# Transformer block: adaptive norm, gated delta rule, softmax attention, gated projections

A Trainium2 kernel in Tile, and a series of changes to it. Each change is traced through the code, then its result is given.

The kernel records every operation through `Machine.record`, which collects dependencies by tile name, partition range and column mask, and `schedule` then orders the operations by rank and stage boost before `issue` emits them. Buffers come from `mem`, which makes the tiles of a tag once and hands them out in rotation, and PSUM comes from `bank`, which rotates two "g", three "d" and three "m" banks. Large products use a high and a low float32r part of each operand and three matmuls each. Two branches, a two-chunk delta-rule recurrence on the "d" banks and eight-head attention on the "m" banks, write the two halves of `obh` and `obl`. The last stages project both halves, mix them with tanh gates, apply the output product and its norm, and add the input.

## The kernel

This version passes the check below.

~~~python
from contextlib import ExitStack
import numpy as np
import concourse.bass as bass
import concourse.tile as tile
from concourse import mybir
from concourse._compat import with_exitstack
F32 = mybir.dt.float32
F32R = mybir.dt.float32r
AF = mybir.ActivationFunctionType
ALU = mybir.AluOpType
AX = mybir.AxisListType
PSUM = bass.MemoryType.PSUM
DRAM = bass.MemoryType.DRAM
P = 128
D = 1024
S = 256
KT = D // P
NT = S // P
H = 4
MH = 8
MD = 64
EPS = 1e-6
BA0 = 2048
MQ0, MK0, MV0, MZ0 = 2056, 2568, 3080, 3592
MG0 = 4104
SCALE = MD ** -0.5
PSI_C, PSI_B1, PSI_B2, PSI_GP, PSI_CW, PSI_GD, PSI_AL, PSI_DT, PSI_N = 0, 8, 16, 24, 32, 80, 81, 89, 97
C_U, C_M, C_BD, C_L16, C_AM, C_E, C_N = 0, 128, 256, 320, 384, 768, 784
BIG = 1e30
class Machine:
    PARTS = ("PE", "ACT", "DVE", "POOL", "SP")
    HOP = 210.0
    TABLES = {AF.Silu: 1, AF.Sqrt: 2, AF.Exp: 3, AF.Tanh: 3}
    TABLE_LOAD = 1300.0
    WINDOW = 3413.0
    BOOST = dict(gram=10900, rec=9400, norm=900, quad=4500, gemm=-7100, gate=6100)
    def __init__(self, nc):
        self.engines = dict(zip(self.PARTS, (nc.tensor, nc.scalar, nc.vector, nc.gpsimd, nc.sync)))
        self.ops = []
        self.past = {}
        self.stage("start")
    def stage(self, name):
        self.name, self.boost = name, self.BOOST.get(name, 0.0)
    def engine(self, part):
        return _Engine(self, part)
    @staticmethod
    def region(ap):
        dims = list(ap.ap)
        if ap.space == DRAM:
            return ap.name, 0, 1, 1
        row, parts = dims[0]
        mask = 1
        for stride, size in reversed(dims[1:]):
            if stride:
                m = mask
                for i in range(1, size):
                    mask |= m << (i * stride)
        return ap.name, ap.offset // row, ap.offset // row + parts, mask << (ap.offset % row)
    def depend(self, op, ap, write, whole_bank):
        name, p0, p1, mask = self.region(ap)
        if name.startswith(("in_", "out_")):
            return
        bank = ap.space == PSUM
        if whole_bank:
            p0, p1, mask = 0, P, (1 << 512) - 1
        kept = []
        for o, q0, q1, m, w in self.past.get(name, ()):
            hit = q0 < p1 and p0 < q1 and m & mask
            cross = bank and (op["part"] == "PE") != (o["part"] == "PE")
            if o is not op and (w or write) and (hit or cross):
                op["deps"][o["n"]] = (o, "data" if w and hit else op["deps"].get(o["n"], (0, "anti"))[1])
            if not (write and p0 <= q0 and q1 <= p1 and not m & ~mask):
                kept.append((o, q0, q1, m, w))
        kept.append((op, p0, p1, mask, write))
        self.past[name] = kept
    def record(self, part, method, args, kw):
        op = dict(n=len(self.ops), part=part, method=method, args=args, kw=kw, deps={}, boost=self.boost, stage=self.name)
        out = kw.get("out", args[0] if args else None)
        outs = [a for a in (out, kw.get("accum_out")) if a is not None]
        ins = [a for a in list(args) + list(kw.values()) if isinstance(a, bass.AP) and not any(a is o for o in outs)]
        for a in ins:
            self.depend(op, a, False, False)
        for a in outs:
            self.depend(op, a, True, part == "PE" and kw.get("start", False))
        op["table"] = next((self.TABLES[a] for a in args if part == "ACT" and type(a) is AF and a in self.TABLES), 0)
        op["cost"], op["late"] = self.price(part, method, out, ins, kw)
        op["heat"] = 0.5 if part == "PE" and min(list(ins[0].ap)[0][1], list(out.ap)[0][1]) <= 64 else 1.0
        self.ops.append(op)
        return op
    @staticmethod
    def behind(op, others):
        for o in others:
            op["deps"].setdefault(o["n"], (o, "order"))
    @staticmethod
    def price(part, method, out, ins, kw):
        def free(ap):
            n = 1
            for _, size in list(ap.ap)[1:]:
                n *= size
            return n
        n = free(out)
        psum = any(a.space == PSUM for a in [out, *ins])
        if method == "dma_start":
            held = n * 4 * list(out.ap)[0][1] / 360.0
            return (50.0, 1900.0 + held) if part == "ACT" else (held, 1900.0)
        if part == "PE":
            if method == "transpose":
                return 108.0, 60.0
            if ins[0].dtype == F32R:
                return max(n / 2.4 + 2, 55.0), 60.0
            return (max(n * 4 / 2.4 + 4, 214.0) if free(ins[0]) > 64 else max(n * 2 / 2.4, 84.0)), 60.0
        if part == "ACT":
            held = sum(isinstance(kw.get(a), bass.AP) for a in ("bias", "scale", "accum_out"))
            return n * 0.833 + (50 if psum else 94) + 93 * held, 0.0
        if part == "DVE":
            if method == "reciprocal":
                return n * 6.2 + 80, 127.0
            if method == "scalar_tensor_tensor":
                return (n + 123) / 0.96, 127.0
            if method == "tensor_tensor_reduce":
                return (n + 66) / 0.96 + 60 * sum(isinstance(kw[a], bass.AP) for a in ("scale", "scalar")), 127.0
            single = method == "tensor_copy" or method.startswith("tensor_scalar")
            return ((n / 2 if single and not psum else n) + 66) / 0.96, 127.0
        return n * 1.8 + 60, 60.0
    def wait(self, o, u, kind):
        if kind == "order":
            return 0.0
        if o["part"] == u["part"] and o["method"] != "dma_start":
            return 0.0 if kind == "anti" or o["part"] == "PE" else o["late"]
        return self.HOP + (o["late"] if kind == "data" or o["part"] == "PE" or o["method"] == "dma_start" else 0.0)
    def schedule(self):
        ops = self.ops
        users = [[] for _ in ops]
        for op in ops:
            for d, kind in op["deps"].values():
                users[d["n"]].append((op, kind))
        for op in reversed(ops):
            op["rank"] = op["cost"] + max((u["rank"] + self.wait(op, u, kind) for u, kind in users[op["n"]]), default=0.0)
        free = dict.fromkeys(self.PARTS, 600.0)
        table = 0
        window, busy, slow = 0, 0.0, 2
        left = [len(op["deps"]) for op in ops]
        ready = {p: [] for p in self.PARTS}
        for op in ops:
            op["from"] = 0.0
            if not left[op["n"]]:
                ready[op["part"]].append(op)
        for _ in ops:
            best = None
            for p in self.PARTS:
                if ready[p]:
                    t = max(free[p], min(o["from"] for o in ready[p]))
                    if best is None or t < best[0]:
                        best = (t, p)
            t, p = best
            o = max((o for o in ready[p] if o["from"] <= t), key=lambda o: (o["rank"] + o["boost"], -o["n"]))
            ready[p].remove(o)
            if o["table"] and o["table"] != table:
                t = max(t, free[p] + self.TABLE_LOAD)
                table = o["table"]
            held = o["cost"]
            if p == "PE":
                while t >= (window + 1) * self.WINDOW:
                    u = min(busy, self.WINDOW) / self.WINDOW
                    slow = 1 if u > (0.5 if slow == 1 else 0.85) else 2
                    busy = 0.0
                    window += 1
                held *= slow
                busy += held * o["heat"]
            o["t"] = t
            free[p] = t + held
            for u, kind in users[o["n"]]:
                u["from"] = max(u["from"], t + held + self.wait(o, u, kind))
                left[u["n"]] -= 1
                if not left[u["n"]]:
                    ready[u["part"]].append(u)
        return sorted(ops, key=lambda o: (o["t"], o["n"]))
    def issue(self):
        for o in self.schedule():
            o["ins"] = getattr(self.engines[o["part"]], o["method"])(*o["args"], **o["kw"])
class _Engine:
    def __init__(self, machine, part):
        self.machine, self.part = machine, part
    def __getattr__(self, method):
        return lambda *args, **kw: self.machine.record(self.part, method, args, kw)
@with_exitstack
def block_kernel(ctx: ExitStack, tc: tile.TileContext, I, out):
    nc = tc.nc
    M = Machine(nc)
    T, A, V, G, DQ = (M.engine(p) for p in Machine.PARTS)
    add, sub, mul = ALU.add, ALU.subtract, ALU.mult
    pool = ctx.enter_context(tc.tile_pool(name="sb", bufs=1))
    ps = ctx.enter_context(tc.tile_pool(name="ps", bufs=1, space=PSUM))
    dram = ctx.enter_context(tc.tile_pool(name="dram", bufs=1, space=DRAM))
    ctx.enter_context(tc.manual_schedule())
    sizes = dict(raw=1024, whi=1024, wlo=1024, wss=1024, x8=2048, xT=2048, vT=1024, mq=1024, mk=1024, mv=1024, X=1024, DT=1024, AT=1024)
    sizes.update(r8=1024, bt=512, vs=512, S1=512, cv=256, jk=128, gw=128, ob=512, obm=256, sms=384, pex=384, tl=512)
    counts = dict(raw=4, whi=4, wlo=4, wss=4, cv=6, jk=2, gw=2, ob=1, obm=2, sms=3, pex=4, tl=3)
    places, turn = {}, {}
    def mem(shape, name, dtype=F32, tag=None):
        n = 1
        for d in shape[1:]:
            n *= d
        tag = tag or name
        if tag not in places:
            places[tag] = [pool.tile([P, sizes.get(tag, n)], dtype, name=f"{tag}_{i}") for i in range(counts.get(tag, 1))]
            turn[tag] = 0
        t = places[tag][turn[tag] % len(places[tag])]
        turn[tag] += 1
        v = t[: shape[0], :n]
        if len(shape) > 2:
            names = "abcd"[: len(shape) - 1]
            v = v.rearrange(f"p ({' '.join(names)}) -> p {' '.join(names)}", **dict(zip(names[1:], shape[2:])))
        return v
    banks = {tag: [ps.tile([P, 512], F32, name=f"bank_{tag}{i}") for i in range(n)] for tag, n in (("g", 2), ("d", 3), ("m", 3))}
    def bank(tag, name):
        n = turn[tag] = turn.get(tag, -1) + 1
        return banks[tag][n % len(banks[tag])]
    def mm(o, l, r, first, last=True):
        return T.matmul(o, l, r, start=first, stop=last, skip_group_check=True)
    def tok(t):
        return slice(t * P, (t + 1) * P)
    def v4(ap):
        return ap.rearrange("p (h c) -> p h c", h=H)
    def v2(ap):
        return ap.rearrange("p (i c) -> p i c", i=2)
    loads = []
    def load(dst, src):
        op = DQ.dma_start(dst, src)
        M.behind(op, loads[-1:])
        loads.append(op)
    def raw(name, i):
        src = I[name][i]
        t = mem([P, src.shape[-1]], f"r_{name}{i}", tag="raw")
        load(t, src)
        return t
    def split(t, name):
        hi = mem(list(t.shape), f"h_{name}", F32R, tag="whi")
        lo = mem(list(t.shape), f"l_{name}", F32R, tag="wlo")
        A.copy(hi, t)
        V.tensor_sub(lo, t, hi)
        return hi, lo
    pr = mem([P, PSI_N + P], "pr")
    load(pr, I["small"])
    ident = pr[:, PSI_N : PSI_N + P]
    xa = mem([P, NT, D], "xa", tag="x8")
    xs = [xa[:, t] for t in range(NT)]
    for t in range(NT):
        load(xs[t], I["x"][tok(t)])
    wss, w1 = {}, {}
    def load_k(k):
        for i in range(2):
            wss[2 * k + i] = mem([P, D], f"wss{2 * k + i}", tag="wss")
            load(wss[2 * k + i], I["wss"][2 * k + i])
        w1[k] = [raw("w1", 2 * k + i) for i in range(2)]
    load_k(0)
    wba = mem([P, KT, 8], "wba")
    load(wba, I["wba"])
    ones = mem([P, P], "ones")
    G.memset(ones, 1.0)
    sc = mem([P, KT], "sc")
    first = A.activation(sc, pr[:, PSI_C : PSI_C + 8], AF.Silu)
    st = mem([P, 4], "st")
    dummy = mem([P, 1], "dummy")
    M.behind(A.activation(dummy, ones[:, 0:1], AF.Sqrt), [first])
    warm = bank("m", "warm")
    for n in range(5):
        mm(warm[:, 0:P], ones, ones, True)
    scb = mem([P, D], "scb", tag="AT")
    for i in range(2):
        b = bank("g", f"scb{i}")
        for j in range(4):
            r = 4 * i + j
            mm(b[:, tok(j)], sc[:, r : r + 1].to_broadcast([P, P]), ident, j == 0)
        A.copy(scb[:, i * 512 : i * 512 + 512], b)
    M.stage("x")
    xT = mem([P, KT, S], "xT", tag="xT")
    xb = [bank(tag, f"xb{q}") for q, tag in enumerate(("d", "d", "d", "m"))]
    for t in range(NT):
        sq = mem([P, D], f"sq{t}", tag=("X", "DT")[t])
        if t == 1:
            A.activation(sq, xs[t], AF.Square, accum_out=st[:, t : t + 1])
        else:
            V.tensor_tensor_reduce(out=sq, in0=xs[t], in1=xs[t], scale=1.0, scalar=0.0, op0=mul, op1=add, accum_out=st[:, t : t + 1])
        r = st[:, 2 + t : 3 + t]
        V.tensor_scalar(r, st[:, t : t + 1], 1.0 / D, EPS, op0=mul, op1=add)
        A.activation(r, r, AF.Sqrt)
        V.reciprocal(r, r)
        dg = mem([P, P], f"dg{t}", tag="gw")
        V.tensor_scalar_mul(dg, ident, r)
        for k in range(KT):
            mm(xb[k // 2][:, (k % 2) * S + t * P : (k % 2) * S + (t + 1) * P], xs[t][:, tok(k)], dg, t == 0 and k % 2 == 0)
    A.copy(xT[:, 1], xb[0][:, S : 2 * S])
    for q in range(1, 4):
        A.copy(xT[:, 2 * q : 2 * q + 2], v2(xb[q]))
    acc1 = [bank(tag, f"acc{n}") for n, tag in enumerate(("g", "g", "m", "m", "d", "d", "d", "m"))]
    hhi = [mem([P, S], f"hhi{i}", F32R, tag=f"hhi{i}") for i in range(KT)]
    hlo = [mem([P, S], f"hlo{i}", F32R, tag=f"hlo{i}") for i in range(KT)]
    ab = mem([P, KT, 2], "ab")
    wbs = mem([P, KT, 2, 8], "wbs", F32R)
    M.stage("ada")
    b2g = mem([P, KT], "b2g")
    V.tensor_scalar_add(b2g, pr[:, PSI_B2 : PSI_B2 + 8], 1.0)
    V.tensor_mul(b2g, b2g, pr[:, PSI_GP : PSI_GP + 8])
    def ada(k):
        gp, b1 = pr[:, PSI_GP + k : PSI_GP + k + 1], pr[:, PSI_B1 + k : PSI_B1 + k + 1]
        for part in range(2):
            w = wss[2 * k + part]
            V.tensor_tensor_reduce(
                out=w, in0=w, in1=scb, scale=gp if part else 1.0, scalar=b2g[:, k : k + 1] if part else b1,
                op0=mul, op1=add, accum_out=ab[:, k, part : part + 1],
            )
    def h_ops(k):
        hf = mem([P, S], f"hf{k}", tag="cv")
        A.activation(hf, xT[:, k] if k else xb[0][:, 0:S], AF.Identity, bias=ab[:, k, 0:1], scale=ab[:, k, 1:2])
        A.copy(hhi[k], hf)
        V.tensor_sub(hlo[k], hf, hhi[k])
    def phase1(k, parts):
        for j in range(16):
            whi, wlo = parts[j // 8]
            c = tok(j % 8)
            a = acc1[j // 2][:, (j % 2) * S : (j % 2 + 1) * S]
            mm(a, whi[:, c], hhi[k], k == 0 and j % 2 == 0, False)
            mm(a, whi[:, c], hlo[k], False, False)
            mm(a, wlo[:, c], hhi[k], False, k == KT - 1)
    for k in range(KT):
        if k > 0:
            load_k(k)
        ada(k)
        h_ops(k)
        phase1(k, [split(w1[k][i], f"w{k}{i}") for i in range(2)])
    A.copy(wbs[:, :, 0], wba)
    V.tensor_sub(wbs[:, :, 1], wba, wbs[:, :, 0])
    M.stage("rest")
    cst = mem([P, C_N], "cst")
    load(cst, I["cst"])
    U = cst[:, C_U : C_U + P]
    MNEG = cst[:, C_M : C_M + P]
    BD = cst[:, C_BD : C_BD + 64]
    L16 = cst[:, C_L16 : C_L16 + 64]
    AM = cst[:, C_AM : C_AM + 384]
    E16 = cst[:, C_E : C_E + 16]
    kq = mem([P, H, 2, S], "kq", tag="xT")
    vT = mem([P, H, S], "vT", tag="vT")
    mqT = mem([P, 4, S], "mqT", tag="mq")
    mkT = mem([P, 4, S], "mkT", tag="mk")
    mv = mem([P, NT, 512], "mv", tag="mv")
    szd = mem([P, H, S], "szd")
    szm = mem([P, H, S], "szm")
    gts = [mem([P, 2, 2, S], f"gts{i}", tag="wss") for i in range(4)]
    def ev_act(dst, fn, scale=1.0):
        return lambda b: A.activation(dst, v2(b), fn, scale=scale)
    silus = []
    def ev_silu(dst):
        return lambda b: silus.append(A.activation(dst, v2(b), AF.Silu))
    jobs = [ev_silu(szd[:, 0:2]), ev_silu(szd[:, 2:4]), ev_silu(szm[:, 0:2]), ev_silu(szm[:, 2:4])]
    jobs += [ev_act(mkT[:, 0:2], AF.Copy), ev_act(mkT[:, 2:4], AF.Copy)]
    jobs += [ev_act(mv[:, :, 0:256], AF.Copy), ev_act(mv[:, :, 256:512], AF.Copy)]
    jobs += [ev_act(gts[m // 2][:, m % 2], AF.Tanh, 0.5) for m in range(8)]
    gate = []
    order = []
    def gate_part(k):
        t = raw("wg", k)
        if k == 0:
            gate.append(mem([P, D], "acg", tag="vT"))
            V.tensor_scalar_mul(gate[0], t, sc[:, 0:1])
        else:
            V.scalar_tensor_tensor(gate[0], t, sc[:, k : k + 1], gate[0], op0=mul, op1=add)
    def gemm(i):
        b = bank("g", f"g{i}")
        for j in range(2):
            whi, wlo = split(raw("w2", 2 * i + j), f"w2{i}{j}")
            for k in range(KT):
                if i in (6, 7):
                    kk, t = 4 * j + k // 2, k % 2
                    c = slice((k // 2) * 256, (k // 2 + 1) * 256)
                    o, h, l = b[:, t * 256 : (t + 1) * 256], hhi[kk][:, tok(t)], hlo[kk][:, tok(t)]
                    op = mm(o, h, whi[:, c], kk == 0 and t == 0, False)
                    mm(o, l, whi[:, c], False, False)
                    last = mm(o, h, wlo[:, c], False, kk == KT - 1)
                else:
                    o = b[:, j * S : (j + 1) * S]
                    op = mm(o, whi[:, tok(k)], hhi[k], j == 0 and k == 0, False)
                    mm(o, whi[:, tok(k)], hlo[k], False, False)
                    last = mm(o, wlo[:, tok(k)], hhi[k], False, k == KT - 1)
                M.behind(op, order[-1:])
                order.append(last)
        jobs[i](b)
    M.stage("conv")
    for i in range(2):
        A.copy(mqT[:, 2 * i : 2 * i + 2], v2(acc1[i]))
    pb = bank("g", "pb")
    for k in range(KT):
        w = wbs[:, k].rearrange("p n c -> p (n c)")
        mm(pb[0:16, 0:S], w, hhi[k], k == 0, False)
        mm(pb[0:16, 0:S], w, hlo[k], False, k == KT - 1)
    lb = mem([16, S], "lb")
    A.copy(lb, pb[0:16, 0:S])
    cvs = {}
    def conv_src(j):
        return acc1[2 + j // 2][:, (j % 2) * S : (j % 2 + 1) * S]
    def conv_tap(j, i):
        return pr[:, PSI_CW + j * 4 + i : PSI_CW + j * 4 + i + 1]
    def conv0(n):
        for j in (2 * n, 2 * n + 1):
            cvs[j] = mem([P, S], f"cv{j}", tag="cv")
            A.activation(cvs[j], conv_src(j), AF.Copy, scale=conv_tap(j, 3))
    def conv1(n):
        for i in (2, 1, 0):
            d = 3 - i
            for j in (2 * n, 2 * n + 1):
                V.scalar_tensor_tensor(cvs[j][:, d:S], conv_src(j)[:, 0 : S - d], conv_tap(j, i), cvs[j][:, d:S], op0=mul, op1=add)
    def conv2(n):
        for j in (2 * n, 2 * n + 1):
            dst = kq[:, j, 0] if j < 4 else (kq[:, j - 4, 1] if j < 8 else vT[:, j - 8])
            silus.append(A.activation(dst, cvs[j], AF.Silu))
    for n in range(6):
        conv0(n)
        conv1(n)
        conv2(n)
    M.stage("gemm")
    for i in range(16):
        gemm(i)
    M.stage("prep")
    pl = bank("d", "pl")
    for t in range(NT):
        T.transpose(pl[:, 16 * t : 16 * t + 16], lb[:, tok(t)], ident[0:16, 0:16])
    lg = mem([P, 2, NT, H], "lg")
    lgt = lg.rearrange("p n t h -> p t n h")
    plv = pl[:, 0:32].rearrange("p (t n b h) -> p t n b h", t=2, n=2, b=2)
    V.tensor_copy(lgt, plv[:, :, 0])
    V.tensor_add(lgt, lgt, plv[:, :, 1])
    sm = mem([P, 13, 8], "sm")
    beta, z, w, q8, g8, gc, eng, sk, rk, b2, kd, rq, _ = (sm[:, i] for i in range(13))
    lga, lgb = lg[:, 1].rearrange("p t h -> p (t h)"), lg[:, 0].rearrange("p t h -> p (t h)")
    V.tensor_add(lga, lga, pr[:, PSI_DT : PSI_DT + 8])
    lgf = lg.rearrange("p n t h -> p (n t h)")
    ex = mem([P, 32], "ex")
    V.scalar_tensor_tensor(ex[:, 0:16], lgf, -1.0, lgf, op0=mul, op1=ALU.min)
    V.tensor_scalar_min(ex[:, 16:24], lgb, 0.0)
    V.tensor_copy(ex[:, 24:32], pr[:, PSI_AL : PSI_AL + 8])
    M.stage("norm")
    ss = mem([P, 2, 8], "ss")
    ktok = mem([P, H, P], "ktok")
    for n in range(2):
        for t in range(NT):
            pt = bank("d", f"kt{n}{t}")
            for h in range(H):
                T.transpose(pt[:, tok(h)], kq[:, h, n, tok(t)], ident)
            if n == 0 and t == 0:
                V.tensor_copy(ktok, v4(pt))
            for h in range(H):
                jk = mem([P, P], f"jk{n}{t}{h}", tag="jk")
                A.activation(jk, pt[:, tok(h)], AF.Square, accum_out=ss[:, n, 4 * t + h : 4 * t + h + 1])
    V.tensor_scalar_add(ss, ss, EPS)
    root = A.activation(ss, ss, AF.Sqrt)
    M.behind(root, silus)
    M.behind(A.activation(ex, ex, AF.Exp), [root])
    V.tensor_copy(sk, ss[:, 0])
    V.reciprocal(ss, ss)
    V.tensor_copy(rk, ss[:, 0])
    V.tensor_scalar_mul(rq, ss[:, 1], P ** -0.5)
    r8 = mem([P, 8, P], "r8", tag="r8")
    for t in range(NT):
        pt = bank("d", f"vt{t}")
        for h in range(H):
            T.transpose(pt[:, tok(h)], vT[:, h, tok(t)], ident)
        V.tensor_tensor(r8[:, 4 * t : 4 * t + 4], v4(pt), sk[:, 4 * t : 4 * t + 4].unsqueeze(2).to_broadcast([P, H, P]), mul)
    M.stage("att")
    obh = mem([P, 2, H, S], "obh", F32R)
    obl = mem([P, 2, H, S], "obl", F32R)
    halves = (slice(0, 64), slice(64, 128))
    rs = mem([P, MH, 2], "rs")
    mx = mem([P, MH, 2], "mx")
    cut = ((0, slice(0, 128)), (1, slice(128, 384)))
    pex = {}
    def scores(h):
        pp = halves[h % 2]
        s_ = bank("m", f"s{h}")
        mm(s_[:, 0:128], mqT[pp, h // 2, 0:P], mkT[pp, h // 2, 0:P], True)
        mm(s_[:, 128:384], mqT[pp, h // 2, P:S], mkT[pp, h // 2, :], False)
        sms = mem([P, 384], f"sms{h}", tag="sms")
        for t, c in cut:
            V.tensor_tensor_reduce(out=sms[:, c], in0=s_[:, c], in1=AM[:, c], scale=1.0, scalar=-3e38, op0=add, op1=ALU.max, accum_out=mx[:, h, t : t + 1])
        V.tensor_scalar_mul(mx[:, h], mx[:, h], -SCALE)
        e = mem([P, 384], f"pex{h}", tag="pex")
        for t, c in cut:
            ex_ = A.activation(e[:, c], sms[:, c], AF.Exp, bias=mx[:, h, t : t + 1], scale=SCALE, accum_out=rs[:, h, t : t + 1])
            M.behind(ex_, [root])
        V.reciprocal(rs[:, h], rs[:, h])
        for t, c in cut:
            V.tensor_scalar_mul(e[:, c], e[:, c], rs[:, h, t : t + 1])
        pex[h] = e
    def values(pair):
        pts = []
        for h in (2 * pair, 2 * pair + 1):
            pt = bank("m", f"pt{h}")
            for i in range(3):
                T.transpose(pt[:, tok(i)], pex[h][:, tok(i)], ident)
            pT = mem([P, 384], f"pT{h}", tag="sms")
            A.copy(pT, pt[:, 0:384])
            pts.append(pT)
        o = bank("m", f"po_m{pair}")
        for i in range(2):
            vc = slice((2 * pair + i) * MD, (2 * pair + i + 1) * MD)
            mm(o[halves[i], 0:S], mv[:, 0, vc], pts[i][:, 0:S], True, False)
        for i in range(2):
            vc = slice((2 * pair + i) * MD, (2 * pair + i + 1) * MD)
            mm(o[halves[i], P:S], mv[:, 1, vc], pts[i][:, S : S + P], False, True)
        obm = mem([P, S], f"obm{pair}", tag="obm")
        V.tensor_mul(obm, o[:, 0:S], szm[:, pair])
        A.copy(obh[:, 1, pair], obm)
        V.tensor_sub(obl[:, 1, pair], obm, obh[:, 1, pair])
    scores(0)
    scores(1)
    for pair in range(4):
        if pair < 3:
            scores(2 * pair + 2)
            scores(2 * pair + 3)
        values(pair)
    M.stage("beta")
    V.tensor_scalar_add(beta, ex[:, 0:8], 1.0)
    e8 = ex[:, 8:16]
    V.tensor_scalar_add(z, e8, 2.0)
    V.reciprocal(beta, beta)
    V.reciprocal(z, z)
    V.tensor_mul(beta, beta, ex[:, 16:24])
    V.tensor_mul(z, z, e8)
    V.tensor_mul(b2, rk, rk)
    V.tensor_mul(w, z, z)
    V.tensor_mul(b2, b2, beta)
    V.tensor_scalar_mul(q8, w, 1.0 / 15)
    for n in (13, 11, 9, 7, 5, 3):
        V.scalar_tensor_tensor(q8, q8, 1.0 / n, w, op0=add, op1=mul)
    V.scalar_tensor_tensor(q8, q8, 1.0, z, op0=add, op1=mul)
    V.tensor_scalar_max(z, lga, 0.0)
    V.scalar_tensor_tensor(q8, q8, 2.0, z, op0=mul, op1=add)
    V.scalar_tensor_tensor(g8, q8, -1.0, ex[:, 24:32], op0=mul, op1=mul)
    pg = bank("d", "pg")
    mm(pg[:, 0:8], U, g8, True)
    mm(pg[:, 8:12], ones, g8[:, 0:4], False)
    V.tensor_copy(gc, pg[:, 0:8])
    V.tensor_sub(kd[:, 0:4], pg[:, 8:12], gc[:, 0:4])
    A.activation(kd[:, 0:4], kd[:, 0:4], AF.Exp)
    A.activation(eng[:, 4:8], gc[:, 4:8], AF.Exp)
    V.tensor_mul(kd[:, 0:4], kd[:, 0:4], b2[:, 0:4])
    V.tensor_scalar_mul(eng[:, 4:8], eng[:, 4:8], -1.0)
    M.stage("decay")
    DT = mem([P, 8, P], "DT", tag="DT")
    qg = mem([P, H, P], "qg")
    for t in range(NT):
        gb = bank("d", f"gb{t}")
        for h in range(H):
            th = 4 * t + h
            gw = mem([P, P], f"gw{th}", tag="gw")
            V.tensor_copy(gw, g8[:, th : th + 1].to_broadcast([P, P]))
            mm(gb[:, tok(h)], gw, U, h == 0)
        for h in range(H):
            th = 4 * t + h
            V.scalar_tensor_tensor(DT[:, th], gb[:, tok(h)], gc[:, th : th + 1], MNEG, op0=sub, op1=ALU.min)
        A.activation(DT[:, 4 * t : 4 * t + 4], DT[:, 4 * t : 4 * t + 4], AF.Exp)
        if t == 1:
            A.activation(qg, v4(gb), AF.Exp)
    M.stage("gram")
    AT = mem([P, 8, P], "AT", tag="AT")
    QT = mem([P, 8, P], "QT")
    for t in range(NT):
        for h2 in range(2):
            pt = bank("d", f"gr{t}{h2}")
            ptv = pt.rearrange("p (h n c) -> p h n c", h=2, n=2)
            for hh in range(2):
                h = 2 * h2 + hh
                mm(ptv[:, hh], kq[:, h, 0, tok(t)], kq[:, h, :, tok(t)], hh == 0)
            for hh in range(2):
                th = 4 * t + 2 * h2 + hh
                V.scalar_tensor_tensor(AT[:, th], ptv[:, hh, 0], b2[:, th : th + 1], DT[:, th], op0=mul, op1=mul)
            th = 4 * t + 2 * h2
            V.tensor_tensor(QT[:, th : th + 2], ptv[:, :, 1], DT[:, th : th + 2], mul)
    V.tensor_mul(qg, qg, kq[:, :, 1, P:S])
    M.stage("subst")
    scr = dram.tile([8, 16, 8, 16], F32, name="scr")
    for b in range(8):
        G.dma_start(scr[b], AT[16 * b : 16 * b + 16, :, 16 * b : 16 * b + 16])
    adb = mem([P, 16, 8, 16], "adb", tag="x8")
    G.dma_start(adb.rearrange("p j t i -> p (j t i)"), scr.rearrange("b j t i -> b (j t i)").unsqueeze(1).to_broadcast([8, 16, 2048]))
    bt = mem([P, 8, 64], "bt", tag="bt")
    for q in range(2):
        hp = slice(64 * q, 64 * q + 64)
        V.tensor_tensor(bt[hp], AT[hp, :, hp], L16[hp].unsqueeze(1).to_broadcast([64, 8, 64]), mul)
    X1 = mem([P, 8, 64], "X1", tag="vs")
    G.memset(X1, 0.0)
    X16 = mem([P, 8, 16], "X16")
    V.tensor_copy(X16, E16.unsqueeze(1).to_broadcast([P, 8, 16]))
    tm = mem([P, 8, 16], "tm")
    for j in range(15):
        n = 15 - j
        V.tensor_tensor(tm[:, :, 0:n], adb[:, j, :, j + 1 :], X16[:, :, j : j + 1].to_broadcast([P, 8, n]), mul)
        V.tensor_sub(X16[:, :, j + 1 :], X16[:, :, j + 1 :], tm[:, :, 0:n])
    M.stage("quad")
    TT = mem([P, 8, P], "TT", tag="DT")
    TN = mem([P, 8, 64], "TN", tag="vT")
    T6 = mem([P, 8, 64], "T6")
    V.tensor_tensor(
        T6.rearrange("p t (b i) -> p t b i", b=4),
        X16.unsqueeze(2).to_broadcast([P, 8, 4, 16]),
        BD.rearrange("p (b i) -> p b i", b=4).unsqueeze(1).to_broadcast([P, 8, 4, 16]),
        mul,
    )
    def quad(name, rows, cols_, f, n):
        b = bank("d", name)
        bv = b.rearrange("p (t c) -> p t c", t=8)
        for th in range(8):
            for q in range(2):
                l, r = f(th, q)
                mm(bv[cols_[q], th, 0:n], l, r, th == 0)
        return bv
    p0 = quad("p0", halves, halves, lambda th, q: (T6[halves[q], th], ident[halves[q], halves[q]]), 64)
    A.copy(TN, p0)
    def eo(ap, e):
        return ap.rearrange("p t (b e i) -> p t b e i", b=2, e=2)[:, :, :, e]
    def eov(ap):
        return ap[:, :, 0:32].rearrange("p t (b i) -> p t b i", b=2)
    def b32(ap):
        return ap.rearrange("p (b i) -> p b i", b=2)
    p1 = quad("p1", halves, halves, lambda th, q: (bt[halves[q], th], eo(TN, 0)[halves[q], th]), 32)
    V.tensor_copy(eo(X1, 0), eov(p1))
    p2 = quad("p2", halves, halves, lambda th, q: (T6[halves[q], th], eo(X1, 0)[halves[q], th]), 32)
    p3 = quad("p3", halves, halves, lambda th, q: (X1[halves[q], th], eo(T6, 1)[halves[q], th]), 32)
    V.tensor_tensor(eo(TN, 0), eo(TN, 0), eov(p2), sub)
    V.tensor_tensor(eo(T6, 1), eo(T6, 1), eov(p3), sub)
    lo32, hi32 = (slice(0, 32), slice(64, 96)), (slice(32, 64), slice(96, 128))
    X2 = mem([P, 8, 32], "X2", tag="S1")
    p1 = quad("p1b", lo32, hi32, lambda th, q: (AT[lo32[q], th, hi32[q]], TN[lo32[q], th, 0:32]), 32)
    for q in range(2):
        (V.tensor_copy if q else A.copy)(X2[hi32[q]], p1[hi32[q], :, 0:32])
    p2 = quad("p2b", hi32, hi32, lambda th, q: (T6[hi32[q], th, 32:64], X2[hi32[q], th]), 32)
    p3 = quad("p3b", hi32, lo32, lambda th, q: (X2[hi32[q], th], T6[hi32[q], th, 32:64]), 32)
    A.mul(TN[32:64, :, 0:32], p2[32:64, :, 0:32], -1.0)
    A.mul(TN[96:128, :, 0:32], p2[96:128, :, 0:32], -1.0)
    V.tensor_scalar_mul(T6[0:32, :, 32:64], p3[0:32, :, 0:32], -1.0)
    V.tensor_scalar_mul(T6[64:96, :, 32:64], p3[64:96, :, 0:32], -1.0)
    G.memset(TT[64:128, :, 0:64], 0.0)
    X4 = mem([P, 8, 64], "X4", tag="bt")
    b = bank("d", "p1c")
    for th in range(8):
        mm(b[64:128, th * 64 : (th + 1) * 64], AT[0:64, th, 64:128], TN[0:64, th], th == 0)
    A.copy(X4[64:128], b[64:128].rearrange("p (t c) -> p t c", t=8))
    V.tensor_copy(TT[0:64, :, 0:64], T6[0:64])
    V.tensor_copy(TT[64:128, :, 64:128], T6[64:128])
    b = bank("d", "p2c")
    for th in range(8):
        mm(b[0:64, th * 64 : (th + 1) * 64], X4[64:128, th], T6[64:128, th], th == 0)
    A.mul(TT[0:64, :, 64:128], b[0:64].rearrange("p (t c) -> p t c", t=8), -1.0)
    M.stage("rec")
    vn = mem([P, 8, P], "vn", tag="X")
    vs = mem([P, H, P], "vs", tag="vs")
    S1 = mem([P, H, P], "S1", tag="S1")
    on = mem([P, 2, H, P], "on", tag="AT")
    so = mem([P, 8], "so")
    def hb(ap):
        return ap.unsqueeze(2).to_broadcast([P, H, P])
    def mmh(dst, l, r, first=True, last=True):
        for h in range(H):
            mm(dst[:, tok(h)], l(h), r(h), first and h == 0, last)
    def o_sq(po, t):
        for h in range(H):
            jk = mem([P, P], f"jo{t}{h}", tag="jk")
            A.activation(jk, po[:, tok(h)], AF.Square, accum_out=so[:, 4 * t + h : 4 * t + h + 1])
    def o_out(po, t):
        V.tensor_tensor(on[:, t], v4(po), hb(so[:, 4 * t : 4 * t + 4]), mul)
        pt = banks["d"][(place + 2 * t) % 3]
        for h in range(H):
            T.transpose(pt[:, tok(h)], on[:, t, h], ident)
        ob = mem([P, H, P], f"ob{t}", tag="ob")
        V.scalar_tensor_tensor(ob, v4(pt), pr[:, PSI_GD : PSI_GD + 1], szd[:, :, tok(t)], op0=mul, op1=mul)
        A.copy(obh[:, 0, :, tok(t)], ob)
        V.tensor_sub(obl[:, 0, :, tok(t)], ob, obh[:, 0, :, tok(t)])
    pv = bank("d", "pv0")
    mmh(pv, lambda h: TT[:, h], lambda h: r8[:, h])
    V.tensor_tensor(vs, v4(pv), hb(kd[:, 0:4]), mul)
    V.tensor_tensor(vn[:, 0:4], v4(pv), hb(b2[:, 0:4]), mul)
    pS = bank("d", "pS")
    mmh(pS, lambda h: ktok[:, h], lambda h: vs[:, h])
    A.copy(S1, v4(pS))
    pk = bank("d", "pk")
    mmh(pk, lambda h: kq[:, h, 0, P:S], lambda h: S1[:, h])
    for h in range(H):
        V.scalar_tensor_tensor(r8[:, 4 + h], pk[:, tok(h)], eng[:, 4 + h : 5 + h], r8[:, 4 + h], op0=mul, op1=add)
    po0 = bank("d", "po0")
    mmh(po0, lambda h: QT[:, h], lambda h: vn[:, h])
    o_sq(po0, 0)
    pv1 = bank("d", "pv1")
    place = turn["d"]
    mmh(pv1, lambda h: TT[:, 4 + h], lambda h: r8[:, 4 + h])
    V.tensor_tensor(vn[:, 4:8], v4(pv1), hb(b2[:, 4:8]), mul)
    po1 = bank("d", "po1")
    mmh(po1, lambda h: qg[:, h], lambda h: S1[:, h], last=False)
    mmh(po1, lambda h: QT[:, 4 + h], lambda h: vn[:, 4 + h], first=False)
    o_sq(po1, 1)
    V.tensor_mul(so, so, rq)
    V.tensor_mul(so, so, rq)
    V.tensor_scalar(so, so, 1.0 / P, EPS, op0=mul, op1=add)
    A.activation(so, so, AF.Sqrt)
    V.reciprocal(so, so)
    V.tensor_mul(so, so, rq)
    o_out(po0, 0)
    o_out(po1, 1)
    M.stage("gate")
    for k in range(8):
        gate_part(k)
    gg = mem([P, D], "gg", tag="mq")
    gpb = mem([P, D], "gpb", tag="mk")
    G.dma_start(gg, I["rows"][0:1].to_broadcast([P, D]))
    G.dma_start(gpb, I["rows"][1:2].to_broadcast([P, D]))
    xr = mem([P, NT, D], "xr", tag="x8")
    G.dma_start(xr, I["x"].rearrange("(t p) d -> p t d", t=NT))
    M.stage("proj")
    mh = [mem([P, S], f"mh{m}", F32R, tag=f"hhi{m}") for m in range(8)]
    ml = [mem([P, S], f"ml{m}", F32R, tag=f"hlo{m}") for m in range(8)]
    outs = [bank(tag, f"out{n}") for n, tag in enumerate(("d", "d", "d", "m"))]
    def out_mm(m, t, hf):
        whi, wlo = wo[m]
        c = slice(hf * 512, hf * 512 + 512)
        o = outs[2 * t + hf]
        mm(o, mh[m][:, tok(t)], whi[:, c], m == 0, False)
        mm(o, ml[m][:, tok(t)], whi[:, c], False, False)
        mm(o, mh[m][:, tok(t)], wlo[:, c], False, m == 7)
    wo = []
    for m in range(8):
        phi, plo = split(raw("wpj", m), f"pj{m}")
        wo.append(split(raw("wo", m), f"wo{m}"))
        b = bank("g", f"y{m}")
        for br in range(2):
            o = b[:, br * S : (br + 1) * S]
            for k in range(4):
                c = tok(4 * br + k)
                mm(o, phi[:, c], obh[:, br, k], br == 0 and k == 0, False)
                mm(o, phi[:, c], obl[:, br, k], False, False)
                mm(o, plo[:, c], obh[:, br, k], False, k == 3)
        mt = mem([P, 2, S], f"mt{m}", tag="tl")
        V.scalar_tensor_tensor(mt, gts[m // 2][:, m % 2], 1.0, v2(b), op0=add, op1=mul)
        mf = mem([P, S], f"mf{m}", tag="cv")
        V.tensor_add(mf, mt[:, 0], mt[:, 1])
        A.mul(mh[m], mf, 0.5)
        V.scalar_tensor_tensor(ml[m], mf, 0.5, mh[m], op0=mul, op1=sub)
        if m == 0:
            for i in range(2):
                pgb = bank("m", f"pgb{i}")
                cs = slice(i * 512, (i + 1) * 512)
                T.matmul(pgb, ones, gate[0][:, cs], start=True, stop=True)
                V.tensor_tensor(gg[:, cs], pgb, gg[:, cs], add)
                V.tensor_mul(gg[:, cs], gg[:, cs], gpb[:, cs])
        if 1 <= m < 7:
            for t in range(NT):
                for hf in range(2):
                    out_mm(m - 1, t, hf)
    M.stage("tail")
    fs = mem([P, NT, 4], "fs")
    for t in range(NT):
        fo = mem([P, D], f"fo{t}", tag=("DT", "X")[t])
        f2 = fs[:, t, 2:3]
        for hf in range(2):
            for m in (6, 7):
                out_mm(m, t, hf)
            cs = slice(hf * 512, (hf + 1) * 512)
            jf = mem([P, 512], f"jf{t}{hf}", tag="r8")
            A.activation(jf, outs[2 * t + hf], AF.Square, accum_out=fs[:, t, hf : hf + 1])
            V.tensor_tensor(fo[:, cs], outs[2 * t + hf], gg[:, cs], mul)
        V.tensor_add(f2, fs[:, t, 0:1], fs[:, t, 1:2])
        V.tensor_scalar(f2, f2, 1.0 / D, EPS, op0=mul, op1=add)
        A.activation(f2, f2, AF.Sqrt)
        V.reciprocal(f2, f2)
        for hf in range(2):
            cs = slice(hf * 512, (hf + 1) * 512)
            V.scalar_tensor_tensor(fo[:, cs], fo[:, cs], f2, xr[:, t, cs], op0=mul, op1=add)
            DQ.dma_start(out[tok(t), cs], fo[:, cs])
    M.issue()
def _cols(v):
    return np.ascontiguousarray(v.reshape(-1, P).T)
def _pack(x, c, w_ada, b_ada, g_pre, g_post, w_in, conv_w, a_log, dt_bias, dn_norm_g, w_proj_dn, w_proj_mb, w_out):
    f = lambda a: np.asarray(a)
    x, c = f(x)[0], f(c)[0]
    w_ada, b_ada, g_pre, g_post, w_in, conv_w = (f(a)[0] for a in (w_ada, b_ada, g_pre, g_post, w_in, conv_w))
    a_log, dt_bias, gdn = (f(a)[0] for a in (a_log, dt_bias, dn_norm_g))
    pdn, pmb, w_out = (f(a)[0] for a in (w_proj_dn, w_proj_mb, w_out))
    order = [4, 5, 6, 7, 0, 1, 2, 3, 8, 9, 10, 11]
    cw = conv_w.reshape(4, 12, P)[:, order].transpose(2, 1, 0).reshape(P, 48)
    rep = lambda v: np.broadcast_to(np.tile(v, 2)[None], (P, 8))
    small = np.concatenate([_cols(c), _cols(b_ada[:D]), _cols(b_ada[D : 2 * D]), _cols(g_pre), cw, gdn[:, None], rep(a_log), rep(dt_bias), np.eye(P)], axis=1)
    wss = w_ada[:, : 2 * D].reshape(D, 2, 8, P).transpose(2, 1, 3, 0).reshape(16, P, D)
    wg = w_ada[:, 2 * D :].reshape(8, P, D)
    wi = w_in.reshape(8, P, -1)
    w1 = np.concatenate([wi[:, :, MQ0 : MQ0 + 512]] + [wi[:, :, o * P : (o + 1) * P] for o in order], axis=2)
    w1 = w1.reshape(8, P, 2, 1024).transpose(0, 2, 1, 3).reshape(16, P, 1024)
    st = [1536, 1792, MZ0, MZ0 + 256, MK0, MK0 + 256]
    w2 = [wi[:, :, s + j * P : s + (j + 1) * P] for s in st for j in range(2)]
    for s in (MV0, MV0 + 256):
        w2 += [wi[4 * j : 4 * j + 4, :, s : s + 256] for j in range(2)]
    w2 += [wi[:, :, MG0 + b * D + m * P : MG0 + b * D + (m + 1) * P] for m in range(8) for b in range(2)]
    w2 = np.stack([a.transpose(1, 0, 2).reshape(P, 1024) for a in w2])
    wba = wi[:, :, BA0 : BA0 + 8].transpose(1, 0, 2)
    pj = np.stack([pdn, pmb]).reshape(2, 4, P, 8, P).transpose(3, 2, 0, 1, 4).reshape(8, P, 1024)
    wo = w_out.reshape(8, P, D)
    rows = np.stack([b_ada[2 * D :], g_post])
    i = np.arange(P)
    p, q = i[:, None], i[None, :]
    tri = np.where(q <= p, 0.0, -BIG)
    cst = np.concatenate(
        [
            q >= p,
            np.where(q >= p, 0.0, -30000.0),
            p // 16 % 4 == q[:, :64] // 16,
            (p // 16 % 2 == 0) & (q[:, :64] // 16 == p // 16 % 4 + 1),
            tri,
            np.zeros((P, P)),
            tri,
            p % 16 == np.arange(16)[None],
        ],
        axis=1,
    )
    d = dict(x=x, small=small, cst=cst, wss=wss, w1=w1, w2=w2, wba=wba, wg=wg, wpj=pj, wo=wo, rows=rows)
    return {n: np.ascontiguousarray(a, dtype=np.float32) for n, a in d.items()}
def kernel(**inputs):
    import concourse.bacc as bacc
    from concourse.bass_utils import run_bass_kernel_spmd
    arrays = _pack(**inputs)
    nc = bacc.Bacc("TRN2", target_bir_lowering=False, num_devices=1)
    I = {n: nc.dram_tensor(f"in_{n}", a.shape, F32, kind="ExternalInput").ap() for n, a in arrays.items()}
    out = nc.dram_tensor("out_0", (S, D), F32, kind="ExternalOutput").ap()
    with tile.TileContext(nc) as tc:
        block_kernel(tc, I, out)
    r = run_bass_kernel_spmd(nc, [{f"in_{n}": a for n, a in arrays.items()}], core_ids=[0])
    return r.results[0]["out_0"].reshape(1, S, D)
~~~

## The check

Each version is built for the chip and then run in the instruction-level simulator with its race detector on. The run must end, and the outputs must be finite and agree with the reference within bounds. A version can fail by a data race (a PSUM bank conflict among them), a semaphore race, a deadlock, NaN or inf, wrong values, a read of memory that it has not written, or a refusal by the build. The simulator fills memory that was never written with NaN and refuses most reads of bytes that still belong to an earlier tile. Tile gives a tile its slot at its first write; tiles of one tag take their slots in the order in which the code first writes them, while other ready work may be reordered; a deadlock over slots is found when the kernel is built.

## Change 1, to the kernel above

~~~diff
--- before.py
+++ after.py
@@ -33,7 +33,7 @@
     TABLES = {AF.Silu: 1, AF.Sqrt: 2, AF.Exp: 3, AF.Tanh: 3}
     TABLE_LOAD = 1300.0
     WINDOW = 3413.0
-    BOOST = dict(gram=10900, rec=9400, norm=900, quad=4500, gemm=-7100, gate=6100)
+    BOOST = dict(gram=44000, rec=16700, norm=-6900, proj=27800, rest=29600, quad=44900, ada=5700, att=45700, conv=-1200, prep=-6900, gemm=-9200)
     def __init__(self, nc):
         self.engines = dict(zip(self.PARTS, (nc.tensor, nc.scalar, nc.vector, nc.gpsimd, nc.sync)))
         self.ops = []
@@ -194,8 +194,8 @@
     dram = ctx.enter_context(tc.tile_pool(name="dram", bufs=1, space=DRAM))
     ctx.enter_context(tc.manual_schedule())
     sizes = dict(raw=1024, whi=1024, wlo=1024, wss=1024, x8=2048, xT=2048, vT=1024, mq=1024, mk=1024, mv=1024, X=1024, DT=1024, AT=1024)
-    sizes.update(r8=1024, bt=512, vs=512, S1=512, cv=256, jk=128, gw=128, ob=512, obm=256, sms=384, pex=384, tl=512)
-    counts = dict(raw=4, whi=4, wlo=4, wss=4, cv=6, jk=2, gw=2, ob=1, obm=2, sms=3, pex=4, tl=3)
+    sizes.update(r8=1024, bt=512, vs=512, S1=512, cv=256, jk=128, gw=128, ob=512, sms=384, pex=384, tl=512)
+    counts = dict(raw=4, whi=4, wlo=4, wss=4, cv=6, jk=2, gw=2, ob=2, sms=3, pex=4, tl=3)
     places, turn = {}, {}
     def mem(shape, name, dtype=F32, tag=None):
         n = 1
@@ -491,7 +491,7 @@
         for t, c in cut:
             V.tensor_scalar_mul(e[:, c], e[:, c], rs[:, h, t : t + 1])
         pex[h] = e
-    def values(pair):
+    def values(pair, po):
         pts = []
         for h in (2 * pair, 2 * pair + 1):
             pt = bank("m", f"pt{h}")
@@ -500,24 +500,28 @@
             pT = mem([P, 384], f"pT{h}", tag="sms")
             A.copy(pT, pt[:, 0:384])
             pts.append(pT)
-        o = bank("m", f"po_m{pair}")
+        o = po[:, (pair % 2) * S : (pair % 2 + 1) * S]
         for i in range(2):
             vc = slice((2 * pair + i) * MD, (2 * pair + i + 1) * MD)
-            mm(o[halves[i], 0:S], mv[:, 0, vc], pts[i][:, 0:S], True, False)
+            mm(o[halves[i]], mv[:, 0, vc], pts[i][:, 0:S], pair % 2 == 0, False)
         for i in range(2):
             vc = slice((2 * pair + i) * MD, (2 * pair + i + 1) * MD)
             mm(o[halves[i], P:S], mv[:, 1, vc], pts[i][:, S : S + P], False, True)
-        obm = mem([P, S], f"obm{pair}", tag="obm")
-        V.tensor_mul(obm, o[:, 0:S], szm[:, pair])
-        A.copy(obh[:, 1, pair], obm)
-        V.tensor_sub(obl[:, 1, pair], obm, obh[:, 1, pair])
     scores(0)
     scores(1)
     for pair in range(4):
         if pair < 3:
             scores(2 * pair + 2)
             scores(2 * pair + 3)
-        values(pair)
+        if pair % 2 == 0:
+            po = bank("m", f"po_m{pair}")
+        values(pair, po)
+        if pair % 2 == 1:
+            hs = slice(pair - 1, pair + 1)
+            obm = mem([P, 2, S], f"obm{pair}", tag="ob")
+            V.tensor_tensor(obm, v2(po), szm[:, hs], mul)
+            A.copy(obh[:, 1, hs], obm)
+            V.tensor_sub(obl[:, 1, hs], obm, obh[:, 1, hs])
     M.stage("beta")
     V.tensor_scalar_add(beta, ex[:, 0:8], 1.0)
     e8 = ex[:, 8:16]
~~~

The change retunes BOOST, packs two head pairs into one bank `po` with one `obm` evacuation per two pairs, and moves `obm` to a two-deep `ob` tag. Two things are to be checked: whether the odd pair's matmuls, issued with `start` False, overwrite rather than accumulate in their columns of `po`, and whether no later `bank("m", ...)` user writes `po`'s bank before `obm` is computed.

The even pair's `mm(o[halves[i]], mv[:, 0, vc], pts[i][:, 0:S], pair % 2 == 0, False)` runs with start True on partitions 0:64 and 64:128 and writes columns 0:256. The Trainium skill's page "PSUM — Partial Sum Buffer" says that such a matmul clears the written bits of the whole bank on its quadrants. Columns 256:512 are then clear, and the odd pair overwrites there as long as nothing sets those bits in between.

`bank` rotates three "m" banks. `warm`, `xb[3]` and three of `acc1` take draws 0 to 4, `scores(0)` to `scores(3)` take 5 to 8, and `po_m0` takes 9, bank 0. `pt0` and `pt1` take 10 and 11, so `scores(4)` takes 12, bank 0 again, and writes columns 0:384. Draw 15, `pt3`, transposes into the same columns.

The only reader of `po` is `obm`, recorded after all of these, so `depend` merely places the overwrites behind the even sums. `obm` then multiplies head 3's transposed probabilities by `szm` in columns 0:256, and the odd pair adds onto the third transpose in 256:384. The attention half is wrong.

Verdict: it gives wrong values.

Result: the version gave wrong values.

~~~text
output 0 (1, 256, 1024): relative error 1.531e-01 (under 2e-2 is asked for); farthest at (0, 95, 673): 38.66968536376953 for -0.36053919792175293
~~~

## Change 2, to the kernel above

~~~diff
--- before.py
+++ after.py
@@ -668,7 +668,7 @@
             A.activation(jk, po[:, tok(h)], AF.Square, accum_out=so[:, 4 * t + h : 4 * t + h + 1])
     def o_out(po, t):
         V.tensor_tensor(on[:, t], v4(po), hb(so[:, 4 * t : 4 * t + 4]), mul)
-        pt = banks["d"][(place + 2 * t) % 3]
+        pt = bank("d", f"ot{t}")
         for h in range(H):
             T.transpose(pt[:, tok(h)], on[:, t, h], ident)
         ob = mem([P, H, P], f"ob{t}", tag="ob")
@@ -690,10 +690,9 @@
     mmh(po0, lambda h: QT[:, h], lambda h: vn[:, h])
     o_sq(po0, 0)
     pv1 = bank("d", "pv1")
-    place = turn["d"]
     mmh(pv1, lambda h: TT[:, 4 + h], lambda h: r8[:, 4 + h])
     V.tensor_tensor(vn[:, 4:8], v4(pv1), hb(b2[:, 4:8]), mul)
-    po1 = bank("d", "po1")
+    po1 = bank("m", "po1")
     mmh(po1, lambda h: qg[:, h], lambda h: S1[:, h], last=False)
     mmh(po1, lambda h: QT[:, 4 + h], lambda h: vn[:, 4 + h], first=False)
     o_sq(po1, 1)
~~~

The change has `o_out` draw its transpose bank from `bank("d", ...)` instead of the index computed from `place`, and moves `po1` to the "m" banks. Two things are to be checked: whether each bank that `o_out` now draws holds nothing still to be read when its transposes write it, and whether `po1`'s "m" bank keeps its sums until `o_sq` and `o_out` have read them.

"d" draws 0 to 28 end with `p2c`. `pv0` is 29 on bank 2, `pS` 30 on bank 0, `pk` 31 on bank 1, `po0` 32 on bank 2 and `pv1` 33 on bank 0. `ot0` becomes 34, bank 1, where `pk` was read by the four `r8[:, 4 + h]` updates. `ot1` becomes 35, bank 2, where `po0` was read by `o_sq(po0, 0)` and by the `on[:, 0]` product inside `o_out(po0, 0)`. All these reads are recorded earlier, and `cross` in `depend` ties each transpose to every earlier non-PE access of its bank. Neither bank holds anything still to be read.

The attention stage draws 20 "m" banks, 5 to 24, so `po1` is draw 25, bank 1. Its first matmul starts with True and the `last=False` and `first=False` passes add per head. The next draws are `outs[3]` at 26, bank 2, and the two `pgb` at 27 and 28, banks 0 and 1. The `pgb` on bank 1 is recorded after `o_out(po1, 1)` and its bank-wide write waits for those reads, so the sums survive.

Verdict: it passes the check.

Result: the version passed the check.

## Change 3, to the kernel above

~~~diff
--- before.py
+++ after.py
@@ -33,7 +33,7 @@
     TABLES = {AF.Silu: 1, AF.Sqrt: 2, AF.Exp: 3, AF.Tanh: 3}
     TABLE_LOAD = 1300.0
     WINDOW = 3413.0
-    BOOST = dict(gram=10900, rec=9400, norm=900, quad=4500, gemm=-7100, gate=6100)
+    BOOST = dict(gram=44000, rec=16700, norm=-6900, proj=27800, rest=29600, quad=44900, ada=5700, att=45700, conv=-1200, prep=-6900, gemm=-9200)
     def __init__(self, nc):
         self.engines = dict(zip(self.PARTS, (nc.tensor, nc.scalar, nc.vector, nc.gpsimd, nc.sync)))
         self.ops = []
@@ -194,8 +194,8 @@
     dram = ctx.enter_context(tc.tile_pool(name="dram", bufs=1, space=DRAM))
     ctx.enter_context(tc.manual_schedule())
     sizes = dict(raw=1024, whi=1024, wlo=1024, wss=1024, x8=2048, xT=2048, vT=1024, mq=1024, mk=1024, mv=1024, X=1024, DT=1024, AT=1024)
-    sizes.update(r8=1024, bt=512, vs=512, S1=512, cv=256, jk=128, gw=128, ob=512, obm=256, sms=384, pex=384, tl=512)
-    counts = dict(raw=4, whi=4, wlo=4, wss=4, cv=6, jk=2, gw=2, ob=1, obm=2, sms=3, pex=4, tl=3)
+    sizes.update(r8=1024, bt=512, vs=512, S1=512, cv=256, jk=128, gw=128, ob=512, sms=384, pex=384, tl=512)
+    counts = dict(raw=4, whi=4, wlo=4, wss=4, cv=6, jk=2, gw=2, ob=2, sms=3, pex=4, tl=3)
     places, turn = {}, {}
     def mem(shape, name, dtype=F32, tag=None):
         n = 1
@@ -491,7 +491,7 @@
         for t, c in cut:
             V.tensor_scalar_mul(e[:, c], e[:, c], rs[:, h, t : t + 1])
         pex[h] = e
-    def values(pair):
+    def values(pair, po):
         pts = []
         for h in (2 * pair, 2 * pair + 1):
             pt = bank("m", f"pt{h}")
@@ -500,24 +500,28 @@
             pT = mem([P, 384], f"pT{h}", tag="sms")
             A.copy(pT, pt[:, 0:384])
             pts.append(pT)
-        o = bank("m", f"po_m{pair}")
+        o = po[:, (pair % 2) * S : (pair % 2 + 1) * S]
         for i in range(2):
             vc = slice((2 * pair + i) * MD, (2 * pair + i + 1) * MD)
-            mm(o[halves[i], 0:S], mv[:, 0, vc], pts[i][:, 0:S], True, False)
+            mm(o[halves[i]], mv[:, 0, vc], pts[i][:, 0:S], pair % 2 == 0, False)
         for i in range(2):
             vc = slice((2 * pair + i) * MD, (2 * pair + i + 1) * MD)
             mm(o[halves[i], P:S], mv[:, 1, vc], pts[i][:, S : S + P], False, True)
-        obm = mem([P, S], f"obm{pair}", tag="obm")
-        V.tensor_mul(obm, o[:, 0:S], szm[:, pair])
-        A.copy(obh[:, 1, pair], obm)
-        V.tensor_sub(obl[:, 1, pair], obm, obh[:, 1, pair])
     scores(0)
     scores(1)
     for pair in range(4):
         if pair < 3:
             scores(2 * pair + 2)
             scores(2 * pair + 3)
-        values(pair)
+        if pair % 2 == 0:
+            po = bank("m", f"po_m{pair}")
+        values(pair, po)
+        if pair % 2 == 1:
+            hs = slice(pair - 1, pair + 1)
+            obm = mem([P, 2, S], f"obm{pair}", tag="ob")
+            V.tensor_tensor(obm, v2(po), szm[:, hs], mul)
+            A.copy(obh[:, 1, hs], obm)
+            V.tensor_sub(obl[:, 1, hs], obm, obh[:, 1, hs])
     M.stage("beta")
     V.tensor_scalar_add(beta, ex[:, 0:8], 1.0)
     e8 = ex[:, 8:16]
@@ -686,7 +690,7 @@
     mmh(pk, lambda h: kq[:, h, 0, P:S], lambda h: S1[:, h])
     for h in range(H):
         V.scalar_tensor_tensor(r8[:, 4 + h], pk[:, tok(h)], eng[:, 4 + h : 5 + h], r8[:, 4 + h], op0=mul, op1=add)
-    po0 = bank("d", "po0")
+    po0 = bank("m", "po0")
     mmh(po0, lambda h: QT[:, h], lambda h: vn[:, h])
     o_sq(po0, 0)
     pv1 = bank("d", "pv1")
~~~

The change retunes BOOST, accumulates two head pairs in one bank `po` with a joint evacuation through the two-deep `ob` tag, and moves `po0` to the "m" banks. Two things are to be checked: whether `po` keeps the even pair's sums through the `scores` and `values` calls before `obm` reads it, and whether `po0` stays intact in its "m" bank until `o_out(po0, 0)` reads it.

`po_m0` is drawn once for pairs 0 and 1. Earlier "m" draws are 0 to 4 for `warm`, `xb[3]` and `acc1`, and 5 to 8 for `scores(0)` to `scores(3)`, so `po_m0` is draw 9, bank 0. `pt0` is 10 and `pt1` is 11; the even pair's sums then land in columns 0:256. Pair 1 first runs `scores(4)`, draw 12, which is bank 0: its start matmul and the one after it write columns 0:384. `pt3`, draw 15, transposes over the same columns. `obm` is recorded after both and is the first reader of `po`, so the dependency lines order the overwrites after the sums and before the read. Columns 0:256 hold head 3's transposed probabilities when `v2(po)` is multiplied by `szm`. `po_m2`, draw 18, loses pair 2 the same way to `pt6`, draw 21.

`po0` is "m" draw 23, bank 2. The next "m" draws are `outs[3]` at 24 and the `pgb` pair, all recorded after `o_out(po0, 0)`, so `po0` stays intact. The attention half alone reaches the projection wrong.

Verdict: it gives wrong values.

Result: the version gave wrong values.

~~~text
output 0 (1, 256, 1024): relative error 1.531e-01 (under 2e-2 is asked for); farthest at (0, 95, 673): 38.66969680786133 for -0.36053919792175293
~~~

## Change 4, to the kernel above

~~~diff
--- before.py
+++ after.py
@@ -33,7 +33,7 @@
     TABLES = {AF.Silu: 1, AF.Sqrt: 2, AF.Exp: 3, AF.Tanh: 3}
     TABLE_LOAD = 1300.0
     WINDOW = 3413.0
-    BOOST = dict(gram=10900, rec=9400, norm=900, quad=4500, gemm=-7100, gate=6100)
+    BOOST = {}
     def __init__(self, nc):
         self.engines = dict(zip(self.PARTS, (nc.tensor, nc.scalar, nc.vector, nc.gpsimd, nc.sync)))
         self.ops = []
~~~

The change empties the BOOST table, so every stage gets a boost of 0.0 and `schedule` orders ready operations by rank alone. Two things are to be checked: whether `depend` records every hazard on the rotating buffers and PSUM banks, so that no needed order rested on the boosts, and whether a bank-wide clear by a `start` matmul stays ordered against every other group in its bank.

`depend` keeps, per tile name, each access with its partition range and column mask. Slots from `mem` and banks from `bank` keep one name through every rotation. An access takes a dependency on each kept entry that overlaps it when either one writes, and an entry is dropped only when a new write covers it, after that write took its dependency. In PSUM, `cross` adds every PE against non-PE pair in a bank where one writes. `schedule` moves an operation into `ready` only when `left` reaches 0, and its `from` is later than the start of each operation it depends on. The boost enters only the `max` over ready operations, so no needed order rested on it.

`record` passes `part == "PE" and kw.get("start", False)`, and `depend` widens that write to 128 partitions and 512 columns. In `phase1`, the start at `k == 0 and j % 2 == 0` is therefore overlapped by the odd `j` group in columns 256:512, which waits for it. A later start in the bank overlaps every earlier matmul and read. Each clear keeps its place, with boosts of 0.0.

Verdict: it passes the check.

Result: the version passed the check.

## Change 5, to the kernel above

~~~diff
--- before.py
+++ after.py
@@ -705,6 +705,58 @@
     V.tensor_mul(so, so, rq)
     o_out(po0, 0)
     o_out(po1, 1)
+    M.stage("att")
+    rs = mem([P, MH, 2], "rs")
+    mx = mem([P, MH, 2], "mx")
+    cut = ((0, slice(0, 128)), (1, slice(128, 384)))
+    pex = {}
+    def scores(h):
+        pp = halves[h % 2]
+        s_ = bank("m", f"s{h}")
+        mm(s_[:, 0:128], mqT[pp, h // 2, 0:P], mkT[pp, h // 2, 0:P], True)
+        mm(s_[:, 128:384], mqT[pp, h // 2, P:S], mkT[pp, h // 2, :], False)
+        sms = mem([P, 384], f"sms{h}", tag="sms")
+        for t, c in cut:
+            V.tensor_tensor_reduce(out=sms[:, c], in0=s_[:, c], in1=AM[:, c], scale=1.0, scalar=-3e38, op0=add, op1=ALU.max, accum_out=mx[:, h, t : t + 1])
+        V.tensor_scalar_mul(mx[:, h], mx[:, h], -SCALE)
+        e = mem([P, 384], f"pex{h}", tag="pex")
+        for t, c in cut:
+            A.activation(e[:, c], sms[:, c], AF.Exp, bias=mx[:, h, t : t + 1], scale=SCALE, accum_out=rs[:, h, t : t + 1])
+        V.reciprocal(rs[:, h], rs[:, h])
+        for t, c in cut:
+            V.tensor_scalar_mul(e[:, c], e[:, c], rs[:, h, t : t + 1])
+        pex[h] = e
+    def values(pair, po):
+        pts = []
+        for h in (2 * pair, 2 * pair + 1):
+            pt = bank("m", f"pt{h}")
+            for i in range(3):
+                T.transpose(pt[:, tok(i)], pex[h][:, tok(i)], ident)
+            pT = mem([P, 384], f"pT{h}", tag="sms")
+            A.copy(pT, pt[:, 0:384])
+            pts.append(pT)
+        o = po[:, (pair % 2) * S : (pair % 2 + 1) * S]
+        for i in range(2):
+            vc = slice((2 * pair + i) * MD, (2 * pair + i + 1) * MD)
+            mm(o[halves[i]], mv[:, 0, vc], pts[i][:, 0:S], pair % 2 == 0, False)
+        for i in range(2):
+            vc = slice((2 * pair + i) * MD, (2 * pair + i + 1) * MD)
+            mm(o[halves[i], P:S], mv[:, 1, vc], pts[i][:, S : S + P], False, True)
+    scores(0)
+    scores(1)
+    for pair in range(4):
+        if pair < 3:
+            scores(2 * pair + 2)
+            scores(2 * pair + 3)
+        if pair % 2 == 0:
+            po = bank("d", f"po_m{pair}")
+        values(pair, po)
+        if pair % 2 == 1:
+            hs = slice(pair - 1, pair + 1)
+            obm = mem([P, 2, S], f"obm{pair}", tag="ob")
+            V.tensor_tensor(obm, v2(po), szm[:, hs], mul)
+            A.copy(obh[:, 1, hs], obm)
+            V.tensor_sub(obl[:, 1, hs], obm, obh[:, 1, hs])
     M.stage("gate")
     for k in range(8):
         gate_part(k)
~~~

The change repeats the attention stage after the `o_out` calls, with two head pairs sharing a "d" bank `po`, and rewrites `obh[:, 1]` and `obl[:, 1]`. Two things are to be checked: whether `mqT`, `mkT`, `mv`, `szm` and `AM` still hold their original contents when the repeat reads them, and whether `po` holds both pairs' complete sums when `obm` is computed.

`mqT` and `mkT` sit in tags "mq" and "mk", whose only other users are `gg` and `gpb`. Their `G.dma_start` calls stand in the "gate" stage, recorded after the repeat, so `depend` makes them wait for its reads. `mv` and `szm` have tags of their own, written only by the `jobs` evacuations, and `AM` is a slice of `cst`, written only by its load. The repeat reads original contents.

`o_out` indexes `banks["d"]` directly and draws nothing, so after `po1` at "d" draw 34, `po_m0` is 35 on bank 2 and `po_m2` is 36 on bank 0. `scores` and `pt` draw only "m" banks, so no other matmul touches `po` between its pairs. The even pair's starts clear bits on partitions 0:64 and 64:128. By the rule on the Trainium skill's page "PSUM — Partial Sum Buffer", the odd pair's first matmul overwrites columns 256:512 where bits are clear, and its second adds in 384:512. Both pairs are complete when `v2(po)` is read. `obh[:, 1]` and `obl[:, 1]` receive the same attention values again.

Verdict: it passes the check.

Result: the version passed the check.

## Change 6, on top of change 2

~~~diff
--- before.py
+++ after.py
@@ -33,7 +33,7 @@
     TABLES = {AF.Silu: 1, AF.Sqrt: 2, AF.Exp: 3, AF.Tanh: 3}
     TABLE_LOAD = 1300.0
     WINDOW = 3413.0
-    BOOST = dict(gram=10900, rec=9400, norm=900, quad=4500, gemm=-7100, gate=6100)
+    BOOST = dict(gram=44000, rec=16700, norm=-6900, proj=27800, rest=29600, quad=44900, ada=5700, att=45700, conv=-1200, prep=-6900, gemm=-9200)
     def __init__(self, nc):
         self.engines = dict(zip(self.PARTS, (nc.tensor, nc.scalar, nc.vector, nc.gpsimd, nc.sync)))
         self.ops = []
@@ -194,8 +194,8 @@
     dram = ctx.enter_context(tc.tile_pool(name="dram", bufs=1, space=DRAM))
     ctx.enter_context(tc.manual_schedule())
     sizes = dict(raw=1024, whi=1024, wlo=1024, wss=1024, x8=2048, xT=2048, vT=1024, mq=1024, mk=1024, mv=1024, X=1024, DT=1024, AT=1024)
-    sizes.update(r8=1024, bt=512, vs=512, S1=512, cv=256, jk=128, gw=128, ob=512, obm=256, sms=384, pex=384, tl=512)
-    counts = dict(raw=4, whi=4, wlo=4, wss=4, cv=6, jk=2, gw=2, ob=1, obm=2, sms=3, pex=4, tl=3)
+    sizes.update(r8=1024, bt=512, vs=512, S1=512, cv=256, jk=128, gw=128, ob=512, sms=384, pex=384, tl=512)
+    counts = dict(raw=4, whi=4, wlo=4, wss=4, cv=6, jk=2, gw=2, ob=2, sms=3, pex=4, tl=3)
     places, turn = {}, {}
     def mem(shape, name, dtype=F32, tag=None):
         n = 1
@@ -606,6 +606,7 @@
         BD.rearrange("p (b i) -> p b i", b=4).unsqueeze(1).to_broadcast([P, 8, 4, 16]),
         mul,
     )
+    halves = (slice(0, 64), slice(64, 128))
     def quad(name, rows, cols_, f, n):
         b = bank("d", name)
         bv = b.rearrange("p (t c) -> p t c", t=8)
@@ -656,6 +657,8 @@
     vs = mem([P, H, P], "vs", tag="vs")
     S1 = mem([P, H, P], "S1", tag="S1")
     on = mem([P, 2, H, P], "on", tag="AT")
+    obh = mem([P, 2, H, S], "obh", F32R)
+    obl = mem([P, 2, H, S], "obl", F32R)
     so = mem([P, 8], "so")
     def hb(ap):
         return ap.unsqueeze(2).to_broadcast([P, H, P])
@@ -686,7 +689,7 @@
     mmh(pk, lambda h: kq[:, h, 0, P:S], lambda h: S1[:, h])
     for h in range(H):
         V.scalar_tensor_tensor(r8[:, 4 + h], pk[:, tok(h)], eng[:, 4 + h : 5 + h], r8[:, 4 + h], op0=mul, op1=add)
-    po0 = bank("d", "po0")
+    po0 = bank("m", "po0")
     mmh(po0, lambda h: QT[:, h], lambda h: vn[:, h])
     o_sq(po0, 0)
     pv1 = bank("d", "pv1")
~~~

The change retunes BOOST, gives `ob` two slots and `obm` default size and count, repeats the `halves`, `obh` and `obl` definitions, and moves `po0` to the "m" banks. Two things are to be checked: whether the second `mem` calls for `obh` and `obl` return the tiles that already hold the attention half, and whether `po0` and `po1` keep their "m" banks until `o_out` reads them.

`mem` makes tiles only under `if tag not in places`. The attention stage already created `places["obh"]` and `places["obl"]`, each with `counts.get(tag, 1)` equal to 1, so the second calls index `turn[tag] % 1` and return a view of the same tile. Nothing is written by the call, so `obh[:, 1]` keeps its contents and `o_out` fills `obh[:, 0]` beside it. `obm` falls back to one slot of 256 columns; the next `V.tensor_mul` into it waits, through `depend`, for the copy and subtract that read it. The second `halves` has equal slices. The boosts only choose among ready operations in `schedule`.

The attention stage ends at "m" draw 24, so `po0` is 25 on bank 1 and `po1` is 26 on bank 2. `outs[3]` is 27 on bank 0, and the `pgb` pair, 28 and 29, is recorded after both `o_out` calls. On the "d" side `pv1` is 32, and `ot0` and `ot1` are 33 and 34, banks 0 and 1, where `pS` and `pk` were already read into `S1` and `r8`. Both sums last until `on` is computed.

Verdict: it passes the check.

Result: the version passed the check.

## Change 7, to the kernel above

~~~diff
--- before.py
+++ after.py
@@ -491,7 +491,7 @@
         for t, c in cut:
             V.tensor_scalar_mul(e[:, c], e[:, c], rs[:, h, t : t + 1])
         pex[h] = e
-    def values(pair):
+    def values(pair, po):
         pts = []
         for h in (2 * pair, 2 * pair + 1):
             pt = bank("m", f"pt{h}")
@@ -517,7 +517,15 @@
         if pair < 3:
             scores(2 * pair + 2)
             scores(2 * pair + 3)
-        values(pair)
+        if pair % 2 == 0:
+            po = bank("m", f"po_m{pair}")
+        values(pair, po)
+        if pair % 2 == 1:
+            hs = slice(pair - 1, pair + 1)
+            obm = mem([P, 2, S], f"obm{pair}", tag="ob")
+            V.tensor_tensor(obm, v2(po), szm[:, hs], mul)
+            A.copy(obh[:, 1, hs], obm)
+            V.tensor_sub(obl[:, 1, hs], obm, obh[:, 1, hs])
     M.stage("beta")
     V.tensor_scalar_add(beta, ex[:, 0:8], 1.0)
     e8 = ex[:, 8:16]
~~~

The change passes a bank `po`, drawn once per two pairs, into `values`, and adds an evacuation after each odd pair from `po` into `obh[:, 1, hs]` and `obl[:, 1, hs]`. Two things are to be checked: whether the matmuls in `values` leave both pairs' sums in `po` for `v2(po)` to read, and whether the added writes leave the correct attention output in `obh` and `obl`.

The body of `values` still holds `o = bank("m", f"po_m{pair}")`, and its four matmuls write that `o`; the parameter `po` is used nowhere in it. "m" draws 0 to 4 precede the stage and `scores(0)` to `scores(3)` take 5 to 8, so the outer `po_m0` is draw 9, bank 0. `pt0` is 10, `pt1` is 11 and the inner `o` is 12, which happens to be bank 0. In pair 1 `scores(4)` is 13, `scores(5)` 14, and `pt2` 15, bank 0: its three transposes overwrite columns 0:384. The inner `o` of pair 1 is 17, bank 2. So `po` holds head 2's transposed probabilities in 0:384 and leftover projection sums of `acc1[3]` in 384:512, and no pair's sums.

Inside `values`, `A.copy(obh[:, 1, pair], obm)` and the subtract into `obl` first store the correct output. The added `A.copy(obh[:, 1, hs], obm)` and its subtract are recorded later over the same columns, and `depend` orders them after. They replace pairs 0 and 1 with `v2(po)` times `szm`, so the projection reads wrong attention values.

Verdict: it gives wrong values.

Result: the version gave wrong values.

~~~text
output 0 (1, 256, 1024): relative error 9.223e-01 (under 2e-2 is asked for); farthest at (0, 72, 131): -165.78562927246094 for 100.71257781982422
~~~
